# A change to a kernel

A Trainium2 kernel in raw Bass. Each change is traced through the code before it is run; then its result is given, and at the end why.

## The inputs

From the reference program:

~~~python
D_MODEL = 1024
BATCH = 1
SEQ = 256
DEPTH = 2
D_FF = 2816
CHUNK = 128
A_GROUPS = 8
A_GROUP_DIM = 128
A_WIDTH = A_GROUPS * A_GROUP_DIM
B_HEAD_DIM = 64
B_WIDTH = D_MODEL
B_HEADS = B_WIDTH // B_HEAD_DIM
DECAY_LORA = 64
AAA_LORA = 64
MV_LORA = 32
GATE_WIDTH = 2 * D_MODEL
SHIFT_WIDTH_FIRST = 3 * B_WIDTH + DECAY_LORA + AAA_LORA
SHIFT_WIDTH_REST = SHIFT_WIDTH_FIRST + MV_LORA
IN_WIDTH_FIRST = GATE_WIDTH + 2 * A_WIDTH + SHIFT_WIDTH_FIRST
IN_WIDTH_REST = GATE_WIDTH + 2 * A_WIDTH + SHIFT_WIDTH_REST
NORM_EPS = 1e-6
LN_EPS = 1e-5
GN_EPS = 64e-5
_first_inputs = first_inputs
_narrow_inputs = first_inputs
GRID_W = 64
CTX_LEN = 256
N_MIXERS = 3
HEAD_DIM = 64
ROPE_BASE = 10000.0
ROPE_PAIRS_PER_AXIS = HEAD_DIM // 4
Q_BLOCK = 128
NEG_INF = -1e30
DIFF_HEADS = D_MODEL // (2 * HEAD_DIM)
NA_HEADS = D_MODEL // HEAD_DIM
NA_KH_MAX = 8
NA_KW = 16
SWA_HEADS = D_MODEL // HEAD_DIM
SWA_KV_HEADS = SWA_HEADS // 4
SWA_WINDOW = 128
CONV_W = 3
def setup_inputs(seed=0):
    out = dict(first_inputs(seed))
    for name, value in second_inputs(seed + 1).items():
        if name != "x":
            out[name + "_2"] = value
    return out
def setup_inputs(seed=0):
    import zlib
    import numpy as np
    out = dict(_drawn_inputs(seed))
    spreads = {}
    factors = {'ada_b_2': 2.918,
     'norm_mix_2': 5.543,
     'ffn_conv_b_2': 7.887,
     'a_subln_2': 5.155,
     'b_rpb_2': 4.207}
    for name, (base, spread) in spreads.items():
        noise = np.random.default_rng([zlib.crc32(name.encode()), seed]).standard_normal(out[name].shape)
        drawn = base * np.exp(spread * noise) if base else spread * noise
        out[name] = __import__('jax').numpy.asarray(drawn.astype(out[name].dtype))
    for name, factor in factors.items():
        out[name] = (out[name] * factor).astype(out[name].dtype)
    return out
~~~

## The kernel

This version passes the check below. Parts that the changes do not touch are left out, as marked.

~~~python
from contextlib import ExitStack, contextmanager
import numpy as np
import concourse.bass as bass
from concourse import mybir
F32 = mybir.dt.float32
F32R = mybir.dt.float32r
ACT = mybir.ActivationFunctionType
ALU = mybir.AluOpType
AX = mybir.AxisListType
P = 128
D = 1024
T = 256
# ... lines 13 to 18 left out
CHUNK = 64
# ... lines 20 to 129 left out
    def next(self, view, k=1):
        if self.i is None:
            self.base[view] = self.base.get(view, 0) + k
            return self.base[view]
        self.local[view] = self.local.get(view, 0) + k
        return self.i * self.per[view] + (self.base.get(view, 0) + self.local[view])
# ... lines 136 to 144 left out
def build(nc, wstream, wada, vecs, cols, consts, x_in, ctx_in, mus, lora, lort, wst, convw, cc, lam,
          toe, rope, out, mod_scr, vfirst_scr):
    ctx = ExitStack()
    with ctx:
# ... lines 149 to 168 left out
        SS = sb("SS", [P, 32])
        RS = sb("RS", [P, 32])
        ST = sb("ST", [P, 64])
        RN = ST[:, 60:62]
        BN = sb("BN", [P, NT, HEADS])
        GAM = sb("GAM", [P, 32])
        MODC = sb("MODC", [P, 2, 4, KT, 2])
        MODS = sb("MODS", [P, 2, 2, KT, 2])
        CB = sb("CB", [P, KT, 32])
        GT = sb("GT", [P, 2, 2, 2, KT])
        arena = ring + (place["at"] - ring + 511) // 512 * 512
        KB = 1024
        def ar(name, kib, shape, dt=F32):
            return sb(name, shape, dt, at=arena + int(kib * KB))
        FT_hi, FT_lo = ar("FT_hi", 8, [P, FT, T], F32R), ar("FT_lo", 30, [P, FT, T], F32R)
        HID = ar("HID", 52, [P, 2, NT, 256])
        XN = ar("XN", 56, [P, NT, D])
        BC = ar("BC", 64, [P, 2, D])
        TF = ar("TF", 72, [P, 2, 512])
        HB_hi, HB_lo = ar("HB_hi", 78, [P, KT, T], F32R), ar("HB_lo", 86, [P, KT, T], F32R)
        R, K, V = ar("R", 0, [P, NT, D]), ar("K", 8, [P, NT, D]), ar("V", 16, [P, NT, D])
        KK, AA = ar("KK", 24, [P, NT, D]), ar("AA", 32, [P, NT, D])
        T1 = ar("T1", 40, [P, NT, D])
        LOR = ar("LOR", 48, [P, NT, 160])
        LORT = ar("LORT", 50, [P, 3, T])
        WA = ar("WA", 56, [P, 2, D])
        MU = ar("MU", 72, [P, SHIFT[1]])
        PREV = ar("PREV", 85, [P, 2, NT, 512])
        DIF = ar("DIF", 40, [P, NT, 512])
        ADAS = ar("ADAS", 89, [P, 2, 512])
        EX = ar("EX", 56, [P, 2, D])
        BP = ar("BP", 72, [P, NT, D])
        GTT = ar("GTT", 77, [CHUNK, P])
        CC_IN, CC = ar("CC_IN", 93, [P, 2 * KT]), ar("CC", 93.5, [P, 2 * KT])
        ABTS = ar("ABT0", 64, [P, 4, 4, P]), ar("ABT1", 80, [P, 4, 4, P])
        LG = ar("LG", 72, [P, 8, 256])
        XX, TM = ar("XX", 40, [P, 8, 2, CHUNK]), ar("TM", 44, [P, 8, CHUNK])
        PM, U = ar("PM", 46, [P, 2, 4, CHUNK]), ar("U", 48, [P, 2, 4, CHUNK])
        S, SG, ST_NEW = (ar(n, at, [P, 4, CHUNK]) for n, at in (("S", 50), ("SG", 52), ("ST_NEW", 53)))
        VA, UA = ar("VA", 8, [P, NT, D]), ar("UA", 16, [P, NT, D])
        MERG, GATE_A, GATE_B = (ar(n, at, [P, NT, D]) for n, at in (("MERG", 24), ("GATE_A", 32), ("GATE_B", 40)))
        WST = ar("WST", 48, [P, 8, P])
        SQ = ar("SQ", 56, [P, NT, D])
        XC = ar("XC", 0, [P, NT, D])
        QTX, QTC = ar("QTX", 8, [P, KT, T]), ar("QTC", 16, [P, KT, T])
        KTT = ar("KTT", 24, [P, KT, 2 * T])
        VV = ar("VV", 40, [P, 4, D])
        PR, PRB = ar("PR", 76, [P, 2, 2, 512]), ar("PRB", 72, [P, 2, 2, 512])
        AT = ar("AT", 84, [P, 2, 512])
        SC = ar("SC", 0, [P, 2, 2, 512])
        BIAS = ar("BIAS", 16, [P, 7, T])
        ROPE = ar("ROPE", 76, [P, 2, NT, 64])
        LAMB = ar("LAMB", 92, [P, 4, HD])
        QK = ar("QK", 64, [P, 512])
        SQH = ar("SQH", 72, [P, 2, 512])
        RB = ar("RB", 62, [P, 2, T])
        JUNK = ar("JUNK", 52, [P, D])
        DIAG = ar("DIAG", 60, [P, NT, P])
        RB_X, DIAG_X = ar("RB_X", 8, [P, T]), ar("DIAG_X", 9, [P, NT, P])
        US = ar("US", 52, [P, 2, NT, 512])
        CV = ar("CV", 76, [P, 2, 4, T])
        HV = ar("HV", 84, [P, 2, 2, T])
        CW = ar("CW", 88, [P, 4, 2 * FT])
        ACC = [ctx.enter_context(nc.psum_tensor(f"ACC{i}", [P, NT, 512], F32)) for i in range(2)]
        TPP = ctx.enter_context(nc.psum_tensor("TP", [P, 2, 512], F32))
        TP = [TPP[:, i, :] for i in range(2)]
        MM = ctx.enter_context(nc.psum_tensor("MM", [P, 2, 512], F32))
        M = [MM[:, i, :] for i in range(2)]
        A4 = [ACC[0][:, 0, :], ACC[0][:, 1, :], ACC[1][:, 0, :], ACC[1][:, 1, :]]
        MOD_BANK, SUM_BANK = (TP[0], A4[0], A4[1]), (A4[1], A4[0], A4[1])
        Y_ = A4[2:4]
        INV = (ACC[1], TPP)
        names = ["land0", "land1", "ada_land0", "ada_land1", "ada_land2", "ada_land3",
                 "ada_land4", "ada_land5", "ada_land6", "ada_land7", "ada_used", "ada_copied", "ada_sum", "gt_ready", "gt_copied", "bc0", "bc1", "kk_ready", "keys_ready", "kk_summed", "v_ready", "rk_land", "hi_ready", "lo_ready",
                 "unit_done", "acc_ready", "acc_free0", "acc_free1", "tp_ready", "tp_free0", "tp_free1",
                 "tf_ready", "hi_feat", "feat_ready", "xn_ready", "ss_ready", "rs_ready", "sil_ready",
                 "hid_ready", "bc_free", "phase_done", "p_ready", "mix_done", "shift0", "shift1", "zero_ready",
                 "mu_land", "mu_rest", "lora_tanh", "lora_tr", "sig_ready", "vsig_ready", "asig_ready",
                 "gn_done", "r_done", "bonus_ready", "merge_done", "res_ready", "x_half", "sq_ready", "sq_free", "diag_ready", "norm_ready",
# ... lines 248 to 254 stand in the diff
                 "o_ready", "o_copied", "o_free", "sc_free", "bias0", "bias1", "bias2", "bias_ready",
                 "bias_free", "u_copy", "x_rest", "table_land", "quarter_ready", "cv_ready", "cv_conv", "sg_ready", "hv_ready", "out_ready",
                 "out_land", "half_ready"]
        sem = {n: ctx.enter_context(nc.semaphore(n)) for n in names}
        block = ctx.enter_context(nc.Block())
        column_table = cols
        def row(v):
            return vecs[v:v + 1, :].broadcast_to([P, D])
        def whole(t):
            return t[:, :, :].rearrange("p t n -> p (t n)")
        def heads(t):
            return t[:, :, :].rearrange("p t (h d) -> p (t h) d", d=HD)
        def shifted(l, n):
            if n == 1:
                return LOR[:, :, 0:SHIFT[l] - 3 * D], SHIFT[l] - 3 * D, 3 * D
            n = max(n, 1)
            half = (n - 1) % 2
            return (R, K, V)[(n - 1) // 2][:, :, 512 * half:512 * half + 512], 512, 512 * (n - 1)
        def arrival(u):
            return raw[:, u % RAW, :], f"land{u % RAW}"
        CHUNKS = (slice(0, CHUNK), slice(CHUNK, 2 * CHUNK))
        def side(ch, n):
            return CHUNKS[ch ^ n % 2]
        def place(n, at=0):
            return slice(at + CHUNK * (n // 2), at + CHUNK * (n // 2) + CHUNK)
        def four(t):
            return t.rearrange("p (n x) -> p n x", x=CHUNK)
        def head(g, n):
            return slice(512 * g + HD * n, 512 * g + HD * n + HD)
        EACH = [[(s, q, hp) for q in range(NT) for hp in range(8)] for s in range(2)]
        ORDER = [0, 0, 1, 0, 1] * 5 + [0] + [1] * 6
        PAIR_TURNS = [EACH[s][ORDER[:n].count(s)] for n, s in enumerate(ORDER)]
        OWN_LAST = 25
        QUADS = [n for n, turn in enumerate(PAIR_TURNS) if turn[2] % 4 == 3]
        ROOT_AT, SCALE_AT, TURN_AT = OWN_LAST + 2, OWN_LAST + 3, OWN_LAST + 4
        def head_out(s, t, k, n=1):
            if s:
                return QTC[:, k:k + n, P * t:P * t + P]
            return XN[:, t, P * k:P * k + n * P].rearrange("p (h n) -> p h n", n=P)
        def turn_column(n):
            s, q, hp = PAIR_TURNS[n]
            return 16 * s + 8 * q + hp
        def bias_rows(n, r):
            q, hp = n // 8, n % 8
            dy = 3 - (2 * q + r)
            return (BIAS[64 * r:64 * r + 64, 2 * (n % 3):2 * (n % 3) + 2, :],
                    toe[hp, :, :, dy:dy + 4, :].rearrange("q h k c -> q h (k c)"))
        def ident(n=P):
            return K_[0:n, C_ID:C_ID + n]
        def diag_of(s, first):
            return DIAG_X if first and s == 0 else DIAG
        def rates_of(s, first):
            return RB_X[:, :] if first and s == 0 else RB[:, s, :]
        @block.sync
        def _(eng):
            x_rows = x_in.rearrange("a (t p) d -> p (a t) d", p=P)
            for u, name in enumerate(("x_land", "x_rest")):
                half = slice(512 * u, 512 * u + 512)
                eng.dma_start(X[:, :, half], x_rows[:, :, half]).then_inc(sem[name], 16)
                eng.dma_start(raw[:, u, :], wstream[u]).then_inc(sem[f"land{u}"], 16)
            def narrow(l):
                for u in low_rank_units(l):
                    eng.wait_ge(sem["lo_ready"], u + 1 - RAW)
                    eng.dma_start(raw[:, u % RAW, 0:unit_width(u)], wstream[u][:, 0:unit_width(u)]) \
                        .then_inc(sem[f"land{u % RAW}"], 16)
            def stream(a, b):
                for u in range(a, a + a % RAW):
                    eng.wait_ge(sem["lo_ready"], u + 1 - RAW)
                    eng.dma_start(raw[:, u % RAW, :], wstream[u]).then_inc(sem[f"land{u % RAW}"], 16)
                with eng.Fori((a + 1) // RAW, b // RAW) as i:
                    for s in range(RAW):
                        eng.wait_ge(sem["lo_ready"], i * RAW + (s + 1 - RAW))
                        eng.dma_start(raw[:, s, :], wstream[bass.ds(i * RAW + s, 1), :, :]
                                      .rearrange("a p n -> p (a n)")).then_inc(sem[f"land{s}"], 16)
                for u in range(b // RAW * RAW, b):
                    eng.wait_ge(sem["lo_ready"], u + 1 - RAW)
                    eng.dma_start(raw[:, u % RAW, :], wstream[u]).then_inc(sem[f"land{u % RAW}"], 16)
            landed = [0] * ADA_SLOTS
            def modulation(l):
# ... lines 334 to 373 left out
        def _(pe):
# ... lines 375 to 522 left out
            def turn(src, n, dst=None, k0=0):
                pe.wait_ge(sem[f"tp_free{st['tp'] % 2}"], c.next(f"tp_free{st['tp'] % 2}"))
                bank = TP[st["tp"] % 2]
# ... lines 526 to 580 left out
            def mixer(l):
# ... lines 582 to 589 left out
                bank = TP[st["tp"] % 2]
# ... lines 591 to 628 left out
                sums(1, C_TRIX)
                for t in range(NT):
                    for q in range(KT):
                        last = mm(M[0][:, 4 * q + 2 * t:4 * q + 2 * t + 2], T1[:, t, P * q:P * q + P],
                                  K_[:, C_CHUNK:C_CHUNK + 2], start=True, stop=True)
                last.then_inc(sem["gam_ready"], 1)
                mod_units(l, 6, 8)
                sums(1, C_TRI)
                for g in range(2):
                    for t in range(NT):
                        wkv_parallel(l, g, t)
                        wkv_chain(l, g, t)
                pe.drain().then_inc(sem["phase_done"], 1)
                c.next("phase_done", 4)
                if l:
                    pe.transpose(M[0][0:CHUNK, 0:P], GT[:, :, :, :, :].rearrange("p l w s k -> p (l w s k)"),
                                 ident()).then_inc(sem["gt_ready"], 1)
                gate_products(24)
                unit_wide(HA_hi, HA_lo, 1)
                st["b"] += 1
                pe.wait_ge(sem["y_done"], c.next("y_done", 2))
                for j in range(3):
                    block_wide(HA_hi, HA_lo)
                block_wide(HA_hi, HA_lo, between=lambda: half_features(R, "r_done", 0))
                block_wide(HA_hi, HA_lo, between=lambda: half_features(R, None, 1))
                block_wide(HA_hi, HA_lo)
                pe.wait_ge(sem["va_ready"], c.next("va_ready"))
                for t in range(NT):
                    pe.wait_ge(sem[f"acc_free{st['b'] % 2}"], c.next(f"acc_free{st['b'] % 2}"))
                    for g in range(8):
                        last = mm(ACC[st["b"] % 2][:, g // 4, P * (g % 4):P * (g % 4) + P], WST[:, g, :],
                                  VA[:, t, P * g:P * g + P], start=True, stop=True)
                    last.then_inc(sem["acc_ready"], 1)
                    st["b"] += 1
                block_wide(HA_hi, HA_lo)
                block_wide(HB_hi, HB_lo, fresh=True, between=lambda: half_features(VA, "xn_ready", 0))
                block_wide(HB_hi, HB_lo, between=lambda: half_features(VA, None, 1))
                block_wide(HA_hi, HA_lo, fresh=True)
                block_wide(HA_hi, HA_lo, between=lambda: half_features(MERG, "merge_done", 0))
                block_wide(HB_hi, HB_lo, fresh=True, mid=lambda: half_features(MERG, "merge_done", 1))
                block_wide(HB_hi, HB_lo, between=lambda: raw_half(0))
            def mod_units(l, a, b):
                for n in range(a, b):
                    group, k = divmod(n, 8)
                    bank = MOD_BANK[group]
                    pe.wait_ge(sem[f"ada_land{n % ADA_SLOTS}"], c.next(f"ada_land{n % ADA_SLOTS}", 16 * ada_parts(n)))
                    for j in range(4):
                        last = mm(bank[32 * j:32 * j + 32, :], CB[:, k, :],
                                  ADW[:, ada_slot(l, n), 512 * j:512 * j + 512], start=k == 0, stop=k == 7)
                    last.then_inc(sem["ada_used"], 1)
            def gate_products(n):
                a, b = st["gate"], min(st["gate"] + n, 24)
                if a == 0:
                    st["b"] += st["b"] % 2
                    pe.wait_ge(sem["acc_free0"], c.next("acc_free0"))
                    pe.wait_ge(sem["lo_ready"], c.next("lo_ready"))
                s = st["u"] % SPLIT
                for i in range(a, b):
                    k, t, m = i // 6, i // 3 % 2, i % 3
                    last = mm(ACC[0][:, t, :], (HA_hi, HA_hi, HA_lo)[m][:, k, P * t:P * t + P],
                              (w_hi, w_lo, w_hi)[m][:, s, 512 * k:512 * k + 512], start=k == 0 and m == 0, stop=False)
                if b == 24:
                    last.then_inc(sem["unit_done"], 1)
                    st["u"] += 1
                st["gate"] = b % 24
            def mod_sums(l, group):
                pe.wait_ge(sem["ada_copied"], 3 * l + group + 1)
                bank = SUM_BANK[group]
                for f in range(4):
                    at = 32 * group + 8 * f
                    last = mm(bank[:, at:at + 8], ADAS[:, group % 2, P * f:P * f + P],
                              K_[:, C_SEL:C_SEL + 8], start=True, stop=True)
                last.then_inc(sem["ada_sum"], 1)
            def turned_keys(i, p):
                g, t = divmod(i, 2)
                for n, src in enumerate((KK, R, AA, K)):
                    last = pe.transpose(TP[1 - p % 2][:, P * n:P * n + P],
                                        src[:, t, P * (4 * g + p):P * (4 * g + p) + P], ident())
                last.then_inc(sem["turned_ready"], 1)
# ... lines 708 to 721 stand in the diff
                for pair in range(2):
                    if pair:
                        pe.wait_ge(sem["abt_ready"], c.next("abt_ready", 2))
                        pe.wait_ge(sem["lg_ready"], c.next("lg_ready"))
                    for p in (2 * pair, 2 * pair + 1):
                        for b in range(2):
                            at = 256 * (p % 2) + P * b
                            for tok in CHUNKS:
                                for hb, of in enumerate(CHUNKS):
                                    last = mm(M[hb][tok, at:at + P].rearrange("p (a n) -> p a n", a=2),
                                              ABT[of, p, 2 + b, tok], ABT[of, p, 0:2, tok], start=True, stop=True)
                    last.then_inc(sem["gram_ready"], 1)
                    if pair == 0:
                        if i == 0:
                            pe.wait_ge(sem["exp_ready"], c.next("exp_ready", 6))
                        unit = 8 + 4 * i
                        mod_units(l, unit, unit + in_grams)
                        if i == 0:
                            mod_sums(l, 0)
                if (g, t) == (1, 0):
                    mod_sums(l, 1)
                if (g, t) == (1, 1):
                    mod_sums(l, 2)
                for h in range(2):
                    if h:
                        mod_units(l, unit + in_grams, unit + in_grams + behind_turn)
                    pe.wait_ge(sem["xt_ready"], c.next("xt_ready"))
                    if i and h == 0:
                        pe.wait_ge(sem["y_done"], c.next("y_done", 2))
                    for n in range(4):
                        for ch, tok in enumerate(CHUNKS):
                            xt, one = XX[tok, 4 * h + n, 1, :], K_[tok, C_ID64:C_ID64 + CHUNK]
                            mm(INV[h][tok, 0, CHUNK * n:CHUNK * n + CHUNK], xt, one, start=True, stop=True)
                            last = mm(INV[h][CHUNKS[1 - ch], 1, CHUNK * n:CHUNK * n + CHUNK], one, xt,
                                      start=True, stop=True)
                    last.then_inc(sem["u_ready"], 1)
                pe.wait_ge(sem["lg_ready"], c.next("lg_ready"))
                if (g, t) == (1, 0) or l and (g, t) == (0, 1):
                    pe.wait_ge(sem["v_ready"], c.next("v_ready"))
                for n in range(8):
                    for ch, tok in enumerate(CHUNKS):
                        mm(M[n % 2][side(ch, n), place(n)], LG[tok, n, P:P + CHUNK], V[tok, t, head(g, n)],
                           start=n < 2, stop=False)
                for j in range(1, 6):
                    for h in range(2):
                        if i == 3 and j > 1 and h == 0:
                            gate_products(1)
                        pe.wait_ge(sem["x_ready"], c.next("x_ready"))
                        for n in range(4):
                            for ch, tok in enumerate(CHUNKS):
                                last = mm(INV[h][CHUNKS[1 - ch], 0, CHUNK * n:CHUNK * n + CHUNK],
                                          LG[tok, 4 * h + n, 0:CHUNK], XX[tok, 4 * h + n, 0, :], start=True, stop=True)
                        last.then_inc(sem["t_ready"], 1)
                    if i == 3 and j > 1:
                        gate_products(1)
                    if j == 5:
                        pe.wait_ge(sem["tm_ready"], c.next("tm_ready"))
                        for n in range(8):
                            for ch, tok in enumerate(CHUNKS):
                                mm(Y_[n % 2][side(ch, n), place(n)], LG[tok, n, P + CHUNK:P + 2 * CHUNK],
                                   V[tok, t, head(g, n)], start=n < 2, stop=False)
                        pe.wait_ge(sem["tm_ready"], c.next("tm_ready"))
                        for n in range(8):
                            for ch in range(2):
                                across = CHUNKS[1 - ch]
                                last = mm(TP[n % 2][side(ch, n), place(n)], TM[across, n, :], XX[across, n, 1, :],
                                          start=True, stop=True)
                            if n >= 6:
                                last.then_inc(sem["u_ready"], 1)
                        break
                    for h in range(2):
                        pe.wait_ge(sem["tm_ready"], c.next("tm_ready"))
                        for n in range(4):
                            for ch, tok in enumerate(CHUNKS):
                                across = CHUNKS[1 - ch]
                                xt, tm = XX[across, 4 * h + n, 1, :], TM[across, 4 * h + n, :]
                                mm(INV[h][tok, 0, CHUNK * n:CHUNK * n + CHUNK], xt, tm, start=True, stop=True)
                                last = mm(INV[h][across, 1, CHUNK * n:CHUNK * n + CHUNK], tm, xt,
                                          start=True, stop=True)
                        last.then_inc(sem["u_ready"], 1)
                pe.wait_ge(sem["x_ready"], c.next("x_ready", 2))
            def wkv_chain(l, g, t):
# ... lines 804 to 809 stand in the diff
                        if i < 2:
                            mod_units(l, 11 + 4 * i, 12 + 4 * i)
                        if i == 3:
                            gate_products(3)
                        pe.wait_ge(sem["s_done"], c.next("s_done"))
                    for n in range(8):
                        of = CHUNKS[n % 2]
                        last = mm(M[n % 2][side(ch, n), place(n)], ABT[of, n // 2, 0, rows], S[of, n // 2, :],
                                  start=False, stop=True)
                    last.then_inc(sem["pp_ready"], 1)
                    for n in range(8):
                        of = CHUNKS[n % 2]
                        mm(Y_[n % 2][side(ch, n), place(n)], ABT[of, n // 2, 1, rows], S[of, n // 2, :],
                           start=False, stop=False)
                    if ch and i < 3:
                        pe.wait_ge(sem["abt_ready"], c.next("abt_ready", 0) + 1)
                    for n in range(8):
                        p, of = n // 2, CHUNKS[n % 2]
                        mm(TP[ch][of, CHUNK * p:CHUNK * p + CHUNK], K[rows, t, head(g, n)], V[rows, t, head(g, n)],
                           start=p == 0, stop=False)
                    pe.wait_ge(sem["pm_even"], c.next("pm_even"))
                    pe.wait_ge(sem["pm_odd"], c.next("pm_odd"))
                    for n in range(8):
                        half = side(ch, n)
                        last = mm(M[n % 2][rows, place(n, 256)], XX[half, n, 1, :], PM[half, n % 2, n // 2, :],
                                  start=False, stop=True)
                    last.then_inc(sem["uu_ready"], 1)
                    if i < 3:
                        if (i, ch) == (0, 0):
                            pe.wait_ge(sem["keys_ready"], c.next("keys_ready"))
                        turned_keys(i + 1, ch)
                    if i == 3:
                        gate_products(3)
                    pe.wait_ge(sem["u_copied"], c.next("u_copied"))
                    for n in range(8):
                        p, of = n // 2, CHUNKS[n % 2]
                        last = mm(TP[ch][of, CHUNK * p:CHUNK * p + CHUNK], AA[rows, t, head(g, n)], U[rows, n % 2, p, :],
                                  start=False, stop=True)
                    last.then_inc(sem["s_ready"], 1)
                    for n in range(8):
                        last = mm(Y_[n % 2][side(ch, n), place(n)], LG[rows, n, CHUNK:P], U[rows, n % 2, n // 2, :],
                                  start=False, stop=True)
# ... lines 852 to 857 stand in the diff
                    block_wide(*((HB_hi, HB_lo) if s else (HA_hi, HA_lo)), fresh=j in (0, 6),
                               between=first_scores if j + 1 == len(turned) else None)
                    if l and j == 0:
                        normed_features(XC, 1)
                    for _, _, (g, _) in turned[j]:
                        half_features(XN, "q_ready", g // 2)
                    if l == 0 and j in (1, 2):
                        normed_half(X, 0, j - 1, first=True)
            def pair_free(pair):
                pe.wait_ge(sem[f"acc_free{pair}"], c.next(f"acc_free{pair}", 0) + 1)
            def first_scores():
                for b in range(2):
                    pe.wait_ge(sem[f"tp_free{b}"], c.next(f"tp_free{b}", 0) + 1)
                st["z"] = (st["b"] + 1) % 2
                pair_free(st["z"])
                scores(0, 0, 0, 0)
            def scores(n, s, q, hp):
                keys = slice(T, 2 * T) if s else slice(0, 2 * T)
                for hb in range(2):
                    rows = slice(HD * hb, HD * hb + HD)
                    pe.wait_ge(sem["sc_free"], c.next("sc_free"))
                    mm(ACC[(n + st["z"]) % 2][:, hb, 0:keys.stop - keys.start], (QTC if s else QTX)[rows, hp, P * q:P * q + P],
                       KTT[rows, hp, keys], start=True, stop=True).then_inc(sem["sc_ready"], 1)
            def turn_probs(n, s, heads_):
                nk = 2 if s else 4
                for hb in range(heads_):
                    pe.wait_ge(sem["mix_ready"], c.next("mix_ready"))
                    pe.wait_ge(sem[f"tp_free{st['tp'] % 2}"], c.next(f"tp_free{st['tp'] % 2}"))
                    for k in range(nk):
                        last = pe.transpose(TP[st["tp"] % 2][:, P * k:P * k + P],
                                            (PRB if heads_ == 2 else PR)[:, n % 2, hb, P * k:P * k + P], ident())
                    last.then_inc(sem["tp_ready"], 1)
                    st["tp"] += 1
            def values(n, s, hp, heads_):
                nk, w = 2 if s else 4, P // heads_
                pe.wait_ge(sem["o_free"], c.next("o_free"))
                for hb in range(heads_):
                    pe.wait_ge(sem["at_ready"], c.next("at_ready"))
                    for k in range(nk):
                        kt = k if s == 0 else 2 + k
                        last = mm(M[n % 2][:, w * hb:w * hb + w], AT[:, st["at"] % 2, P * k:P * k + P],
                                  VV[:, kt, P * hp + w * hb:P * hp + w * hb + w], start=k == 0, stop=k == nk - 1)
                    st["at"] += 1
                last.then_inc(sem["o_ready"], 1)
            def values_across(n, hp):
                pe.wait_ge(sem["o_free"], c.next("o_free"))
                pe.wait_ge(sem["at_ready"], c.next("at_ready", 2))
                for k in range(4):
                    for hb in range(2):
                        rows = slice(HD * hb, HD * hb + HD)
                        last = mm(M[n % 2][rows, 0:P], VV[:, k, P * hp + HD * hb:P * hp + HD * hb + HD],
                                  AT[:, (st["at"] + hb) % 2, P * k:P * k + P], start=k == 0, stop=k == 3)
                st["at"] += 2
                last.then_inc(sem["o_ready"], 1)
            def head_feature(s, g):
                pe.wait_ge(sem["xn_ready"], c.next("xn_ready"))
                pe.wait_ge(sem[f"tp_free{st['tp'] % 2}"], c.next(f"tp_free{st['tp'] % 2}"))
                for k in range(2):
                    for t in range(NT):
                        last = pe.transpose(TP[st["tp"] % 2][:, (NT * k + t) * P:(NT * k + t + 1) * P],
                                            head_out(s, t, 2 * g + k)[:, 0, :], ident())
                last.then_inc(sem["tp_ready"], 1)
                st["tp"] += 1
            def head_features(s):
                for g in range(KT // 2):
                    head_feature(s, g)
            def attend_pair():
                turn_probs(0, 0, 1)
                pair_free(1 - st["z"])
                scores(1, *PAIR_TURNS[1])
                scores(2, *PAIR_TURNS[2])
                for n in range(1, 33):
                    if n < 30:
                        scores(n + 2, *PAIR_TURNS[n + 2])
                    values(n - 1, PAIR_TURNS[n - 1][0], PAIR_TURNS[n - 1][2], 1)
                    if n < 32:
                        turn_probs(n, PAIR_TURNS[n][0], 1)
                    if n - TURN_AT in (0, 1):
                        for g in (2 * (n - TURN_AT), 2 * (n - TURN_AT) + 1):
# ... lines 937 to 991 left out
        class Side:
# ... lines 993 to 1009 left out
            def bank(self):
                self.tp += 1
                return TP[(self.tp - 1) % 2]
# ... lines 1013 to 1027 left out
        def _(act):
# ... lines 1029 to 1157 left out
            def turned(n, p):
                act.wait_ge(sem["turned_ready"], c.next("turned_ready"))
                act.activation(ABTS[n % 2][:, p, :, :].rearrange("p a n -> p (a n)"), TP[1 - p % 2][:, :], ACT.Copy) \
                    .then_inc(sem["abt_ready"], 1)
            def wkv(l, n, between=None):
# ... lines 1163 to 1175 left out
                for j in range(1, 6):
                    for h in range(2):
# ... lines 1178 to 1182 left out
                        else:
                            act.activation(XX[:, h:8:2, 1, :],
                                           TP[h][:, 0:256].rearrange("p (n x) -> p n x", n=4),
# ... lines 1186 to 1189 left out
                for ch, rows in enumerate(CHUNKS):
                    act.wait_ge(sem["pp_ready"], c.next("pp_ready"))
                    act.activation(PM[rows, 0, :, :], four(M[0][rows, 0:256]), ACT.Copy).then_inc(sem["pm_even"], 1)
                    act.wait_ge(sem["uu_ready"], c.next("uu_ready"))
                    act.activation(U[rows, :, :, :].rearrange("p a n x -> p a (n x)"), MM[rows, :, 256:512], ACT.Copy) \
                        .then_inc(sem["u_copied"], 1)
                    if n < 3:
                        turned(n + 1, ch)
# ... lines 1198 to 1485 left out
        def _(dve):
# ... lines 1487 to 1699 left out
                v = vector()
                tt(KK[:, :, :], K[:, :, :], both(v), ALU.mult).then_inc(sem["kk_ready"], 1)
                dve.drain().then_inc(sem["bc_free"], 1)
                dve.wait_ge(sem["ss_ready"], c.next("ss_ready"))
                dve.tensor_reduce(SS[:, :], heads(AA), AX.X, ALU.add)
                dve.drain().then_inc(sem["kk_summed"], 1)
                rates(32, floor=1e-24)
            def mask(col, n, width=P):
                return K_[:, col:col + width].unsqueeze(1).broadcast_to([P, n, width])
            def mod_columns(l, group):
                dve.wait_ge(sem["ada_sum"], 3 * l + group + 1)
                sums = SUM_BANK[group][:, 32 * group:32 * group + 32] \
                    .rearrange("p (f j s) -> p f j s", f=4, j=4)
                for m in (2 * group, 2 * group + 1):
                    at = G_ADA + 48 * l + 8 * m
                    bias = COL[:, at:at + 8].rearrange("p (a f) -> p f a", f=4).unsqueeze(3).broadcast_to([P, 4, 2, 2])
                    if m in (2, 5):
                        dst = GT[:, l, m // 3, :, :].rearrange("p s (a f) -> p f a s", f=4)
                    else:
                        dst = MODC[:, l, (0, 1, None, 2, 3)[m], :, :].rearrange("p (a f) s -> p f a s", f=4)
                    tt(dst, sums[:, :, 2 * (m % 2):2 * (m % 2) + 2, :], bias, ALU.add)
                dve.drain()
                if group != 1:
                    w = group // 2
                    gain = (G_NMIX, G_NFFN)[w] + 8 * l
                    stt(MODS[:, l, w, :, :], MODC[:, l, 2 * w + 1, :, :], 1.0, per_head(COL[:, gain:gain + 8], KT, 2),
                        ALU.add, ALU.mult)
            def wkv(l, g, t):
                if (g, t) == (0, 0):
                    scaled_keys(1)
                if l and (g, t) == (0, 1):
                    v_residual(slice(1, 2), 0)
                    dve.drain().then_inc(sem["v_ready"], 1)
                if t == 0:
                    dve.drain()
                    dve.memset(S[:, :, :], 0.0)
                    dve.drain().then_inc(sem["s_zero"], 1)
                if (g, t) == (0, 0):
                    scaled_rest(1)
                    dve.drain().then_inc(sem["keys_ready"], 1)
                for h in range(2):
                    dve.wait_ge(sem["gram_ready"], c.next("gram_ready"))
                    for hb in range(2):
                        last = tt(LG[:, 4 * h + hb:4 * h + 4:2, :], M[hb][:, :].rearrange("p (a n) -> p a n", a=2),
                                  mask(C_GRAM, 2, 256), ALU.mult)
                    last.then_inc(sem["lg_ready"], 1)
                    dve.drain()
                    low = LG[:, 4 * h:4 * h + 4, 0:CHUNK]
                    tt(low, low, mask(C_ID64, 4, CHUNK), ALU.add)
                    dve.drain()
                    tt(XX[:, 4 * h:4 * h + 4, 1, :], low, mask(C_PAIR_T, 4, CHUNK), ALU.mult).then_inc(sem["xt_ready"], 1)
                for group in {(0, 1): (0,), (1, 1): (1, 2)}.get((g, t), ()):
                    mod_columns(l, group)
                for j in range(5):
                    for h in range(2):
                        dve.wait_ge(sem["t_ready"], c.next("t_ready"))
                        tt(TM[:, 4 * h:4 * h + 4, :], INV[h][:, 0, 0:256].rearrange("p (n x) -> p n x", n=4),
                           mask(C_LEVEL + CHUNK * j, 4, CHUNK), ALU.mult).then_inc(sem["tm_ready"], 1)
                    if g and j in (2, 3):
                        split(1)
                    if (g, t) == (0, 0) and j < 3:
                        shift_mix(l, 6, (j,))
                        if l == 0 and j == 2:
                            dve.drain().then_inc(sem["v_ready"], 1)
                    if l and (g, t) == (0, 1) and j < 3:
                        v_residual(slice(0, 2), 1, (j,))
                        if j == 2:
                            dve.drain().then_inc(sem["v_ready"], 1)
                    if g == 0 and j >= 3:
                        bonus(l, g, t, j - 3)
                    if g and j in (0, 1, 4):
                        bonus(l, g, t, min(j, 2))
                if g == 0:
                    bonus(l, g, t, 2)
                for ch, rows in enumerate(CHUNKS):
                    at = 16 * g + 2 * t + ch
                    gam = GAM[:, at:at + 13:4].unsqueeze(2).broadcast_to([P, 4, CHUNK])
                    other = CHUNKS[1 - ch]
                    dve.wait_ge(sem["pp_ready"], c.next("pp_ready"))
# ... lines 1779 to 1785 stand in the diff
                    y = four(R[:, t, 512 * g:512 * g + 512])
                    dve.tensor_copy(y[rows, 0:8:2, :], four(Y_[0][rows, 0:256]))
                    dve.tensor_copy(y[rows, 1:8:2, :], four(Y_[1][other, 0:256])).then_inc(sem["y_done"], 1)
                    dve.drain()
            def pass_block():
                e.skip(2, 1)
                split(2)
            def group_norm():
                dve.tensor_reduce(SS[:, :], heads(R), AX.X, ALU.add)
                dve.drain()
                ts(RS[:, :], SS[:, :], -1.0 / HD, None, ALU.mult)
                dve.drain()
                tt(heads(R), heads(R), per_head(RS[:, :], 32, HD), ALU.add)
                dve.drain()
                tt(whole(T1), whole(R), whole(R), ALU.mult)
                dve.drain()
                dve.tensor_reduce(SS[:, :], heads(T1), AX.X, ALU.add)
                dve.drain()
                pass_block()
                rates(32, HD, GN_EPS)
                dve.wait_ge(sem["rs_ready"], c.next("rs_ready"))
                tt(heads(R), heads(R), per_head(RS[:, :], 32, HD), ALU.mult)
                v = vector()
                dve.drain()
                tt(R[:, :, :], R[:, :, :], both(v), ALU.mult)
                dve.drain().then_inc(sem["bc_free"], 1)
                pass_block()
                v = vector()
                tt(R[:, :, :], R[:, :, :], both(v), ALU.add)
                dve.drain().then_inc(sem["bc_free"], 1)
                dve.wait_ge(sem["bonus_ready"], c.next("bonus_ready"))
                tt(whole(R), whole(R), whole(SQ), ALU.add)
                dve.drain().then_inc(sem["gn_done"], 1)
                dve.drain().then_inc(sem["r_done"], 1)
            def mixer(l):
                if l == 0:
                    dve.wait_ge(sem["table_land"], c.next("table_land", 16))
                raw_features(G_MIX + 8 * l, ffn_residual, narrow=True)
                for n in range(7):
                    e.skip(2, 1)
                    if n < 5:
                        split(2)
                    if n == 0:
                        dve.wait_ge(sem["mu_land"], c.next("mu_land", 32))
                    if n == 2:
                        dve.wait_ge(sem["mu_rest"], c.next("mu_rest", 16))
                    if l == 0 and n == 2:
                        lam_factor()
                    if n == 5:
                        unit_keys()
                    if n < 6:
                        shift_mix(l, n)
                e.skip_turns(1)
                prepare(l)
                e.b += 4
                c.next("acc_ready", 4)
                for g in range(2):
                    for t in range(NT):
                        wkv(l, g, t)
                e.b += e.b % 2
                phase()
                group_norm()
                if l:
                    dve.wait_ge(sem["gt_ready"], c.next("gt_ready"))
                    dve.tensor_copy(GTT[:, :], M[0][0:CHUNK, 0:P]).then_inc(sem["gt_copied"], 1)
                dve.wait_ge(sem["wst_land"], c.next("wst_land", 16))
                tt(WST[:, :, :], WST[:, :, :], mask(C_TRIU, 8), ALU.mult)
                pass_block()
                pass_block()
                features_plain(HB_hi, HB_lo, (0,))
                dve.wait_ge(sem["gelu_ready"], c.next("gelu_ready", 2))
                dve.tensor_reduce(ST[:, 0:2], VA[:, :, :], AX.X, ALU.add)
                dve.drain()
                ts(ST[:, 2:4], ST[:, 0:2], -1.0 / D, None, ALU.mult)
                dve.drain()
                for t in range(NT):
                    ts(VA[:, t, :], VA[:, t, :], ST[:, 2 + t:3 + t], None, ALU.add)
                dve.drain().then_inc(sem["res_ready"], 1)
                pass_block()
                dve.wait_ge(sem["ss_ready"], c.next("ss_ready"))
# ... lines 1866 to 2442 left out
~~~

## The check

Each version is built for the chip and then run in the instruction-level simulator with its race detector on. The run must end, and the outputs must be finite and agree with the reference within bounds. A version can fail by a data race, a semaphore race, a deadlock, NaN or inf, wrong values, a read of memory that it has not written, or a refusal by the build. The simulator fills memory that was never written with NaN and refuses most reads of bytes that still belong to an earlier tile.

## Change 1, to the kernel above

~~~diff
--- before.py
+++ after.py
@@ -248,7 +248,7 @@
                  "rb_ready", "rs_pre", "cw_land", "rope_land", "exp_ready",
                  "exp_used", "param_land", "v_stored", "vf_land", "gam_ready", "turned_ready", "abt_ready",
                  "gram_ready", "lg_ready", "xt_ready", "t_ready", "tm_ready", "u_ready", "x_ready", "pp_ready",
-                 "pm_even", "pm_odd", "uu_ready", "u_copied", "s_ready", "y_ready", "s_done", "y_done",
+                 "pm_even", "pm_odd", "uu_ready", "u_copied", "s_ready", "y_ready", "s_done", "st_read", "y_done",
                  "s_zero", "wst_land", "va_ready", "gelu_ready", "gate_ready", "const_land", "x_land",
                  "ctx_land", "cc_land", "cc_ready", "mod_stored", "lam_ready", "lam_exp",
                  "lam_land", "q_ready", "sc_ready", "max_ready", "prob_ready", "mix_ready", "at_ready",
@@ -708,14 +708,14 @@
             def wkv_parallel(l, g, t):
                 i = 2 * g + t
                 ABT = ABTS[i % 2]
-                in_grams, behind_turn = ((2, 1), (2, 1), (3, 1), (4, 0))[i]
+                in_grams, behind_turn = ((1, 2), (1, 2), (2, 2), (4, 0))[i]
                 if i == 0:
                     pe.wait_ge(sem["keys_ready"], c.next("keys_ready"))
                     pe.wait_ge(sem["ada_copied"], 3 * l + 1)
                     turned_keys(i, 0)
                     turned_keys(i, 1)
                 else:
-                    pe.wait_ge(sem["s_done"], c.next("s_done"))
+                    pe.wait_ge(sem["st_read"], c.next("st_read", 2))
                 for p in (2, 3):
                     pe.wait_ge(sem["abt_ready"], c.next("abt_ready"))
                     turned_keys(i, p)
@@ -804,6 +804,8 @@
                 i = 2 * g + t
                 ABT = ABTS[i % 2]
                 for ch, rows in enumerate(CHUNKS):
+                    if i and ch == 0:
+                        pe.wait_ge(sem["s_done"], c.next("s_done"))
                     if t == 0 and ch == 0:
                         pe.wait_ge(sem["s_zero"], c.next("s_zero"))
                     if ch:
@@ -852,6 +854,7 @@
                     last.then_inc(sem["y_ready"], 1)
                 if i == 3:
                     c.next("s_done")
+                    c.next("st_read", 2)
             def project(l):
                 turned = turned_after(l)
                 for j, (s, _, _) in enumerate(projections(l)):
@@ -1779,7 +1782,7 @@
                     dve.tensor_copy(PM[other, 1, :, :], four(M[1][other, 0:256])).then_inc(sem["pm_odd"], 1)
                     tt(SG[:, :, :], S[:, :, :], gam, ALU.mult)
                     dve.wait_ge(sem["s_ready"], c.next("s_ready"))
-                    tt(ST_NEW[:, :, :], four(TP[ch][:, 0:256]), gam, ALU.mult)
+                    tt(ST_NEW[:, :, :], four(TP[ch][:, 0:256]), gam, ALU.mult).then_inc(sem["st_read"], 1)
                     dve.drain()
                     tt(S[:, :, :], ST_NEW[:, :, :], SG[:, :, :], ALU.add).then_inc(sem["s_done"], 1)
                     dve.wait_ge(sem["y_ready"], c.next("y_ready"))
~~~

### Trace

1. The hunks in order.
 - `names` gains `"st_read"`, one more semaphore.
 - `in_grams, behind_turn` goes from (2,1),(2,1),(3,1),(4,0) to (1,2),(1,2),(2,2),(4,0): modulation units per place, banks `MOD_BANK`.
 - `wkv_parallel`, i>0: the `s_done` wait becomes a `st_read` wait of step 2, ahead of `turned_keys(i, 2)`, which writes TP.
 - `wkv_chain`: `if i and ch == 0` waits `s_done`.
 - End of chain, i==3: `c.next("st_read", 2)` is added.
 - DVE: the `ST_NEW` multiply, which reads `TP[ch]`, increments `st_read`.

2. Semaphore budget. The core has 256 semaphores, of which some are reserved; the list shown is roughly 150 names, so one more fits. All names are distinct.

3. Counts of `st_read`. DVE increments once per (g,t,ch): 8 per layer. PE waits at i=1,2,3 for 2, 4, 6, and adds 2 at the end, making 8. Layer 1 starts from 8 and waits for 10, matching the first two increments of that layer. If the layer loop is unrolled or uses `next`'s per-iteration form, the 8 is consistent either way. `st_read` has one incrementing engine.

4. Counts of `s_done`. DVE gives 8 per layer. Within the chain, the `if ch:` branch contains `pe.wait_ge(sem["s_done"], c.next("s_done"))`: one per chain, 4 per layer. The new wait gives one for i=1,2,3, and the final `c.next("s_done")` one: 8. Chain 0 ch1 waits for 1; chain 1 ch0 for 2; chain 1 ch1 for 3. Before the change the value 2 was awaited at the start of parallel 1. The numbers stay equal.

5. What did the old `s_done` wait protect? First, TP: `turned_keys(i, 2)` writes `TP[1]` and `turned_keys(i, 3)` writes `TP[0]`. Their last readers are the `ST_NEW` multiplies of chain i-1, ch1 reading TP[1] and ch0 TP[0]. `st_read` at 2i means both reads have completed, because the increment sits on the reading instruction. ACT's earlier read of `TP[1 - p % 2]` through `turned` is covered by the `abt_ready` wait ahead of each call.

6. Does anything else in parallel need `s_done`? Grams write M[0], M[1]. M's last readers in chain i-1 are ACT's copies into PM and U and DVE's `PM[other, 1]` copy. The PE waits on `pm_even`, `pm_odd` and `u_copied` of ch1 precede its last chain matmuls, so those reads are done. SBUF operand ABT is ACT-written and awaited. LG and XX are written by DVE in its own order: the y copies and `y_ready` wait precede the next `gram_ready` wait. DVE overwriting LG while PE reads it for Y is closed by `y_ready`, which DVE awaits.

7. S for the new chain. Chain i ch0 reads `S[of, n // 2, :]` in the pp matmuls. For t=1 (i=1,3) the S written by ch1 of the previous chain is needed; the new wait for value 2i stands before them. For t=0 (i=2) DVE memsets S after a drain and `s_zero` is awaited next. The memset follows `s_done`'s write on DVE with drains between. ST_NEW is not touched by PE.

8. Modulation units. i=0: mixer does units 6,7; `unit=8`; grams did 8,9, behind 10, chain `mod_units(l, 11, 12)`. Now grams 8, behind 9,10; same 11. i=1: 12, then 13,14, chain 15. i=2: unit 16: grams 16,17, behind 18,19. i=3: 20..23, behind none. The union is unchanged and in order. `behind_turn` uses run at h=1, in order after grams.

9. `mod_sums` places. At i=0, `mod_sums(l, 0)` waits `ada_copied` for group 0, units 0..7, unaffected. Group 1 comprises 8..15; `mod_sums(l, 1)` at (1,0), i=2, follows unit 15. At (1,0) it now precedes units 18,19 rather than only 19. Its bank is SUM_BANK[1]=A4[0]; group 2's accumulation bank MOD_BANK[2]=A4[1]. Different banks.

10. Bank hazard of moved units. Is MOD_BANK shared with INV? Group 1 accumulates in A4[0]=ACC[0][:,0], group 2 in A4[1]=ACC[0][:,1]. INV is ACC[1] and TPP, and Y_ is ACC[1]. SUM_BANK[0]=A4[1] is read by DVE `mod_columns(l, 0)` at (0,1), while group 2 begins at i=2 unit 16. PE at i=2 follows that read through later `tm_ready` waits. SUM_BANK[1]=A4[0] is read at (1,1) and group 2 lies in A4[1]. For group 2, `mod_sums(l, 2)` writes A4[1] after `ada_copied`. Nothing moved earlier.

11. Could later units starve? `ada_land` loads wait on `ada_used`, counted in the same order; moved units sit behind `xt_ready` waits of h=0, which depend only on DVE grams. The h=0 inverse matmuls write ACC[1], awaited `y_done`. At h=1, INV[1]=TPP; units precede `xt_ready`. ADA slot loads are in left-out lines, but those counts are unchanged. `ada_copied` group 0 still comes before units 8+ at its wait.

12. TP at h=1 and the y copies: INV[1] writes TP banks after ACT read `turned_keys(i,3)`, awaited by `abt_ready` 2 in pair 1. INV[0]=ACC[1] is guarded by `y_done`.

13. Deadlock: `st_read` of ch1 is raised after `s_ready`, which PE issues before parallel i. The `s_done` wait follows one small add. No cycle appears. The multiply carrying the increment is followed by a drain before S is added.

14. Forecast: a pass. The riskiest new access is the transpose into TP before S is written, closed by `.then_inc(sem["st_read"], 1)` on the multiply that reads TP, with S itself closed by the `s_done` wait at `if i and ch == 0`.

Verdict before the run: it passes the check (chance of passing: 90 in 100).

### Result

The version passed the check. It also gave the right result on a Trainium2 chip.

## Why change 1 passed

A near version deadlocked:

~~~text
DeadlockException: Deadlock detected!
simulate(): machine quiescent with 30 timeline(s) still parked — deadlock:
  core 0 I-14259: parked on SemWait { wait: SyncWait { sync_type: semaphore, id: 110, ant_name: Some("ada_used"), wait_mode: sem_ge_imm, wait_value: Some(24), wait_reg: None }, receive_overhead_ns: 8 }
  core 0 I-17416: parked on SemWait { wait: SyncWait { sync_type: semaphore, id: 112, ant_name: Some("ada_sum"), wait_mode: sem_ge_imm, wait_value: Some(3), wait_reg: None }, receive_overhead_ns: 7 }
[cut]
~~~

From that version to this one:

~~~diff
--- before.py
+++ after.py
@@ -709,5 +709,5 @@
                 i = 2 * g + t
                 ABT = ABTS[i % 2]
-                in_grams, behind_turn = ((1, 2), (1, 2), (2, 2), (2, 2))[i]
+                in_grams, behind_turn = ((1, 2), (1, 2), (2, 2), (4, 0))[i]
                 if i == 0:
                     pe.wait_ge(sem["keys_ready"], c.next("keys_ready"))
~~~

The weakest place is the order of the modulation units against `mod_sums(l, 2)`. At i=3 PE runs `unit = 8 + 4 * i`, which is 20, and `(4, 0)` issues units 20 to 23 between the gram pairs. Only then does `if (g, t) == (1, 1)` reach `mod_sums(l, 2)`, whose first act is `pe.wait_ge(sem["ada_copied"], 3 * l + group + 1)`. All 24 units of the layer have then been issued, so every `ada_used` increment comes without anything that stands behind the wait.

With `(2, 2)` two units, 22 and 23, move to `if h:`, behind that wait on the same in-order PE program. `ada_used` then stays at 22. The message shows a waiter for `ada_used` at 24 and one for `ada_sum` at 3. The second is DVE's `dve.wait_ge(sem["ada_sum"], 3 * l + group + 1)` with l=0, group 2. The first is likely the copy of group 2 that raises `ada_copied`; its code is left out, and PE's own wait is not in the printed part of the message. The deciding rule, that a wait must not precede its producer on one queue, comes from the code; the message agrees with it, and the one-line repair that passed bears it out.

The relaxed `s_done` wait holds too: `st_read` guards DVE's reads of TP, and S is awaited at `if i and ch == 0`.

The trace in hindsight. The forecast was right. Steps 3, 4, 5 and 7 settle the replaced wait: the counts of 8 per layer and the S reads recount correctly. Step 8 sets down units 20 to 23 with none behind, but neither it nor step 9 ties them to the group 2 wait, the place where the near version stopped.

Step 5 is false in "Their last readers are the `ST_NEW` multiplies": that holds for `TP[1]`, but `TP[0]` is read later by ACT's `turned(n + 1, ch)` with ch 1. The `abt_ready` wait before `turned_keys(i, 3)` covers it.

Step 2's "roughly 150 names" is high: the list holds 132 with `st_read`, and the conclusion stands. Step 6 names only DVE as writer of XX; ACT writes `XX[:, h:8:2, 1, :]` as well. Step 11 rests partly on left-out lines for the `ada_land` loads. The pass settles the slot-load doubt for this input.

To carry over. When matmuls on one in-order queue are moved later, check that none lands behind a wait, on that same queue, whose increment needs those matmuls finished; here all 24 `ada_used` increments must come before `mod_sums(l, 2)`.
